# A change to a kernel

A Trainium2 kernel in raw Bass. Each change is traced through the code before it is run; then its result is given, and at the end why.

## The inputs

From the reference program:

~~~python
D_MODEL = 1024
BATCH = 1
SEQ = 256
DEPTH = 2
HEAD_DIM = 64
N_HEADS_A = 4
N_HEADS_B = 4
N_HEADS_C = 4
N_HEADS_D = 4
N_KV_D = 2
DIFF_DIM = HEAD_DIM // 2
IDX_HEADS = 8
IDX_DIM = 64
TOPK_MAX = 256
WINDOW = 128
BLOCK = 128
D_FF = 4 * D_MODEL
D_PLE = 256
ROPE_THETA = 10000.0
EPS = 1e-6
NEG_INF = -1e30
MIX_WIDTH = (N_HEADS_A + N_HEADS_B + N_HEADS_C + N_HEADS_D) * HEAD_DIM
SPLIT_WIDTHS = (
    N_HEADS_A * HEAD_DIM, N_HEADS_A * HEAD_DIM, N_HEADS_A * HEAD_DIM,
    IDX_HEADS * IDX_DIM, IDX_DIM, IDX_HEADS,
    N_HEADS_B * HEAD_DIM, N_HEADS_B * HEAD_DIM, N_HEADS_B * HEAD_DIM,
    N_HEADS_B,
    N_HEADS_C * HEAD_DIM, N_HEADS_C * HEAD_DIM, N_HEADS_C * HEAD_DIM,
    N_HEADS_D * HEAD_DIM, N_KV_D * HEAD_DIM, N_KV_D * HEAD_DIM,
)
D_IN = sum(SPLIT_WIDTHS)
D_MIX = D_MODEL
A_DIM = D_MIX // 4
A_GROUPS = 4
A_CHUNK = 128
B_HEAD_DIM = 128
B_DIM = D_MIX // 2
B_HEADS = B_DIM // B_HEAD_DIM
B_CONV = 4
B_CHUNK = 64
C_HEAD_DIM = 64
C_QBLOCK = 128
def setup_inputs(seed=0):
    out = dict(first_inputs(seed))
    for name, value in second_inputs(seed + 1).items():
        if name != "x":
            out[name + "_2"] = value
    return out
def setup_inputs(seed=0):
    import zlib
    import numpy as np
    out = dict(_drawn_inputs(seed))
    spreads = {}
    factors = {'lambda_q2': 3.304,
     'a_ln_g_2': 25.028,
     'a_ln_b_2': 28.665,
     'a_bs_2': 7.547,
     'b_norm_g_2': 14.982}
    for name, (base, spread) in spreads.items():
        noise = np.random.default_rng([zlib.crc32(name.encode()), seed]).standard_normal(out[name].shape)
        drawn = base * np.exp(spread * noise) if base else spread * noise
        out[name] = __import__('jax').numpy.asarray(drawn.astype(out[name].dtype))
    for name, factor in factors.items():
        out[name] = (out[name] * factor).astype(out[name].dtype)
    return out
~~~

## The kernel

This version passes the check below. Parts that the changes do not touch are left out, as marked.

~~~python
import math
from contextlib import ExitStack
import numpy as np
import concourse.bass as bass
from concourse import mybir
F32 = mybir.dt.float32
F32R = mybir.dt.float32r
I32 = mybir.dt.int32
U32 = mybir.dt.uint32
ALU = mybir.AluOpType
ACT = mybir.ActivationFunctionType
AX_X = mybir.AxisListType.X
P = 128
D = 1024
S = 256
NTB = S // P
KT = D // P
DEPTH = 2
# ... lines 19 to 23 left out
D_FF = 4 * D
# ... lines 25 to 39 left out
NE = 8
N_TAPS = DEPTH * 4 * 12
ALPHA = (2.0 * DEPTH) ** 0.25
R = 5
# ... lines 44 to 49 left out
assert JT * D == KT * HALF and 16 * HALF == (R + H) * SLOT + 2 * KT * S
CT_N = 2 * NE + 2
PIECES = [(0, 512), (512, 512), (1024, HALF - 1024)]
DVE_AHEAD = 3
ACT_AHEAD = 4
def consts():
    i = np.arange(P)
    s_, t_ = i[:, None], i[None, :]
    cols, at = [], {}
    def put(name, a):
        a = np.asarray(a, np.float32).reshape(P, -1)
        at[name] = (sum(c.shape[1] for c in cols), a.shape[1])
        cols.append(a)
    half = HD // 2
    inv = (np.float32(10000.0) ** (-np.arange(half, dtype=np.float32) / np.float32(half))).astype(np.float32)
    inv32 = (np.float32(10000.0) ** (-np.arange(16, dtype=np.float32) / np.float32(16))).astype(np.float32)
    put("ident", np.eye(P))
    put("inv_freq", np.broadcast_to(np.concatenate([inv, inv32])[None], (P, 48)))
    put("one", np.ones((P, 1)))
    put("eps", np.full((P, 1), EPS))
    put("mhalf", np.full((P, 16), -0.5))
    causal = np.where(i[None, :] <= i[:, None], 0.0, BIG)
    put("nm", np.concatenate([np.zeros((P, P)), causal], 1))
    slide = np.where(i[None, :] > i[:, None], 0.0, BIG)
    put("nm_slide", np.concatenate([slide, causal], 1))
    for tb in range(NTB):
        t = tb * P + i[:, None]
        s = np.arange((tb + 1) * P)[None, :]
        n = np.zeros((P, (tb + 1) * P))
        for window, dil in ((128, 1), (512, 4), (2048, 16)):
            n += (s <= t) & ((t - s) % dil == 0) & (t - s <= window)
        put(f"nm_dil{tb}", np.where(n > 0, -np.log(np.maximum(n, 1)), BIG))
    put("upper1", np.concatenate([s_ <= t_, np.ones((P, P))], 1))
    put("before", s_ < t_)
    same = (s_ // CHUNK) == (t_ // CHUNK)
    put("chunk_upper", same & (s_ <= t_))
    put("chunk_ones", same)
    r_, q_ = i[:, None] % CHUNK, np.arange(CHUNK)[None, :]
    put("nm_chunk", np.where(r_ <= q_, 0.0, BIG))
    for l in range(LEVELS):
        b = 1 << l
# ... lines 91 to 96 stand in the diff
    put("cos2", np.concatenate([np.cos(ang), np.cos(ang)], 2).transpose(1, 0, 2))
    put("sin2", np.concatenate([-np.sin(ang), np.sin(ang)], 2).transpose(1, 0, 2))
    return np.ascontiguousarray(np.concatenate(cols, 1)), at
class Signal:
    def __init__(self, sem):
        self.sem, self.made, self.seen = sem, 0, {}
# ... lines 103 to 105 left out
def build(nc, at, n_const, const_d, w, out_d):
    ctx = ExitStack()
    def sb(name, shape, dt=F32):
        return ctx.enter_context(nc.sbuf_tensor(name, shape, dt))
    def sig(name):
        return Signal(ctx.enter_context(nc.semaphore(name)))
    def parts_at(name, base, o, shape):
        return nc.alloc_sbuf_tensor_at(name, shape, F32R, offset=base + 4 * o)
    def padded_to(n):
        at_ = (nc.sbuf_base + 31) // 32 * 32
        if at_ % n:
            sb(f"gap_at_{at_}", [P, -at_ % n // 4])
        assert nc.sbuf_base % n == 0, nc.sbuf_base
        return nc.sbuf_base
    LINE = 1024
    ring_base = padded_to(LINE)
    ring = sb("ring", [P, R, SLOT])
    ring_lo = parts_at("ring_lo", ring_base, 0, [P, R, SLOT])
    ring_hi = sb("ring_hi", [P, H, SLOT], F32R)
    xTh_base = padded_to(LINE)
    xTh = sb("xTh", [P, KT, S], F32R)
    xTl_base = padded_to(LINE)
    xTl = sb("xTl", [P, KT, S], F32R)
    X = sb("X", [P, NTB, D])
    XN = sb("XN", [P, NTB, D])
    VEC = sb("VEC", [P, 2, D])
    ARENA_N = 17472
    arena_base = padded_to(LINE)
    ARENA = sb("ARENA", [P, ARENA_N])
    AT_ = sb("AT_", [P, 8, P])
    RW = sb("RW", [P, KT, NE])
    RWS = sb("RWS", [P, KT, 2 * NE], F32R)
    RWh, RWl = RWS[:, :, 0:NE], RWS[:, :, NE:]
    C = sb("C", [P, n_const])
    COLS = sb("COLS", [P, N_TAPS + 8])
    SM = sb("SM", [P, 900])
# ... lines 142 to 147 stand in the diff
    def c(name):
        o, n = at[name]
        return C[:, o:o + n]
    ident = c("ident")
# ... lines 152 to 178 left out
    def ar(o, n):
        assert o + n <= ARENA_N, (o, n)
        return ARENA[:, o:o + n]
    PROJ = ar(0, NTB * D_IN).rearrange("p (t n) -> p t n", t=NTB)
    o = NTB * D_IN
    QKT = ar(o, 21 * S).rearrange("p (b s) -> p b s", b=21)
    o += 21 * S
    L = ar(o, 2 * 4 * S).rearrange("p (b m s) -> p b m s", b=2, m=4)
# ... lines 187 to 189 left out
    o += 2 * 4 * S
    PT = ar(o, 1024).rearrange("p (k m t) -> p k m t", k=2, m=4)
    o += 1024
    IDR = parts_at("IDR", arena_base, o, [P, P])
    MKC = parts_at("MKC", arena_base, o + 128, [P, 2 * P])
    MKS = parts_at("MKS", arena_base, o + 384, [P, 2 * P])
# ... lines 196 to 198 left out
    MKA = parts_at("MKA", arena_base, o, [P, NTB, S])
    NMA = ar(o, 512).rearrange("p (t s) -> p t s", t=2)
    o += 512
    TAPS = AT_[0:N_TAPS, 6, :]
    ABS = AT_[0:8, 7, :]
    PLE = AT_[:, 0:4, :].rearrange("p (t k) n -> p t (k n)", t=NTB)
    IKD = AT_[:, 0:6, :].rearrange("p (q t) n -> p q t n", q=3)
    LF = sb("LF", [P, NTB, 4])
    GL = sb("GL", [P, NTB, 4])
    BETA = sb("BETA", [P, NTB, 4])
    ROT = sb("ROT", [P, 384])
# ... lines 210 to 217 left out
    hTh = parts_at("hTh", arena_base, 0, [P, 32, S])
    hTl = parts_at("hTl", arena_base, 32 * S, [P, 32, S])
    HB = XN[:, :, :].rearrange("p b (t n) -> p b t n", t=NTB)
    PLETh = parts_at("PLETh", arena_base, 64 * S, [P, 2, S])
    PLETl = parts_at("PLETl", arena_base, 66 * S, [P, 2, S])
    PLR = ar(0, NTB * D).rearrange("p (t n) -> p t n", t=NTB)
# ... lines 224 to 226 left out
    PAD = ar(o2, 12 * (S + 3)).rearrange("p (b s) -> p b s", b=12)
# ... lines 228 to 231 left out
    o2 += 12 * (S + 3)
    CV = ar(o2, 12 * S).rearrange("p (b s) -> p b s", b=12)
    o2 += 12 * S
# ... lines 235 to 247 left out
    AC = AT_[:, 0:4, :].rearrange("p b (i t) -> p (b i) t", i=2)
# ... lines 249 to 251 left out
    QKT2 = nc.alloc_sbuf_tensor_at("QKT2", [P, 4, S], F32, offset=xTh_base)
    PT2 = nc.alloc_sbuf_tensor_at("PT2", [P, 2, 4, P], F32, offset=xTh_base + 4 * 4 * S)
    L2 = nc.alloc_sbuf_tensor_at("L2", [P, 2, 4, S], F32, offset=xTl_base)
    R2A, R2B = XN[:, 0, 256:768], XN[:, 1, 256:768]
    ALN = sb("ALN", [P, 2, 2, 256])
    hT2h = parts_at("hT2h", arena_base, 0, [P, FT2, S])
    hT2l = parts_at("hT2l", arena_base, FT2 * S, [P, FT2, S])
    HS = ar(2 * FT2 * S, 2 * NTB * CH2).rearrange("p (b t n) -> p b t n", b=2, t=NTB)
    HB2 = ar(2 * FT2 * S + 1024, 2 * NTB * CH2).rearrange("p (b t n) -> p b t n", b=2, t=NTB)
# ... lines 261 to 267 stand in the diff
    HBe = ar(2 * FT2 * S + HALF, HALF).rearrange("p (j q) -> p j q", j=JT)
    YBh = parts_at("YBh", arena_base, om + 2560, [P, D])
    YBl = parts_at("YBl", arena_base, 2 * FT2 * S + 2 * HALF + 1024, [P, D])
    xgTh = parts_at("xgTh", arena_base, om + 3584, [P, KT, P])
    xgTl = parts_at("xgTl", arena_base, 2 * FT2 * S + 2 * HALF, [P, KT, P])
    e_raw = nc.alloc_sbuf_tensor_at("e_raw", [P, KT, HALF], F32, offset=ring_base)
    e_lo = parts_at("e_lo", ring_base, 0, [P, KT, HALF])
    e_hi = parts_at("e_hi", ring_base, KT * HALF, [P, KT, HALF])
    RK = ar(om + 4608, NTB * CT_N).rearrange("p (t e) -> p t e", t=NTB)
    CW = ar(om + 4608 + 64, NTB * CT_N).rearrange("p (t e) -> p t e", t=NTB)
    LG = ar(om + 4608 + 192, NTB * NE).rearrange("p (t e) -> p t e", t=NTB)
    SELECTED = ar(om + 4608 + 208, 2 * NTB * NE).rearrange("p (w t e) -> p w t e", w=2, t=NTB)
    SEL, OH = SELECTED[:, 0], SELECTED[:, 1]
    TOPV = ar(om + 4608 + 240, NTB * 8).rearrange("p (t e) -> p t e", t=NTB)
# ... lines 282 to 287 stand in the diff
    x_loaded = [sig("x_loaded0"), sig("x_loaded1")]
    c_loaded = [sig("first_tables_loaded"), sig("tables_loaded")]
    pos_loaded = sig("positions_loaded")
    rows_loaded = sig("rows_loaded")
    loaded = sig("params_loaded")
# ... lines 293 to 310 left out
    dstep, astep, pstep = sig("dve_step"), sig("act_step"), sig("pool_step")
# ... lines 312 to 327 left out
    idx_s, idx_taken = sig("index_dots"), sig("index_dots_taken")
    silu_ready, hb_ready = sig("silu_ready"), sig("hidden_ready")
    out_done = sig("out_written")
    m_flag, f_out, f_r, f_p = sig("overflow_flag"), sig("result_ready"), sig("final_dve"), sig("final_pool")
# ... lines 332 to 338 stand in the diff
    r_ms, r_root = sig("router_norm_moments"), sig("router_norm_roots")
    z_h, z_l, z_s = sig("last_y_high_part"), sig("last_y_low_part"), sig("last_scattered")
    r_g, r_h, r_l = sig("first_gather_half"), sig("first_tokens_high"), sig("first_tokens_low")
    n_use = {"pe": 0, "dve": 0, "act": 0}
# ... lines 343 to 345 left out
    def step(eng, ins, s):
        ins.then_inc(s.sem, 1)
        s.made += 1
        eng.wait_ge(s.sem, s.made)
# ... lines 350 to 375 left out
    for l in range(DEPTH):
# ... lines 377 to 384 left out
    for l in range(DEPTH):
# ... lines 386 to 393 left out
    def floats_of(use):
        return sum(m * D if c0 is None else 4 * m for _, c0, m in use)
    def slot_cols_of(buf, slot, width):
        return buf[:, slot, 0:4 * width].rearrange("p (k n) -> p k n", k=4)
    def slot_rows_of(buf, slot, n):
        return buf[:, slot, 0:n * D].rearrange("p (k n) -> p k n", k=n)
    @block.sync
    def _(sp):
# ... lines 402 to 420 left out
        for tb in range(NTB):
            sp.dma_start(X[:, tb, :], w["x"][0, tb * P:(tb + 1) * P, :]).then_inc(x_loaded[tb].sem, 16)
# ... lines 423 to 435 left out
        def expert(i, e):
            ds = bass.ds(e, 1)
# ... lines 438 to 449 left out
        sp.wait_ge(m_flag.sem, 1)
        over = sp.value_load(FLAG[0:1, 0:1], min_val=0, max_val=1)
# ... lines 452 to 454 left out
        for q, (tb, cs) in enumerate([(0, slice(0, D)), (1, slice(0, D // 2)), (1, slice(D // 2, D))]):
# ... lines 456 to 459 left out
    def maps(kind, j=0):
# ... lines 461 to 469 left out
    UNITS = [(kind, j, tb) for tb in range(NTB) for kind, j in (("c", 0), ("c", 1), ("d", 0), ("b", 0), ("a", 0))]
# ... lines 471 to 496 left out
    def _(pe):
# ... lines 498 to 540 left out
        def cols_tile(slots, j, tb, width, bank, groups=range(4)):
# ... lines 542 to 547 left out
        def rows_tile(slots, m, ah, al, k0, n, tb, out, groups=range(4)):
# ... lines 549 to 558 left out
        def lead(src, ready, part, banks_of, slots_per_half, tail, after_first=None):
            slots = []
# ... lines 561 to 595 left out
        def chunk_cols(width, banks, by):
            banks_free(banks)
            for j in range(2):
                slots = weights()
# ... lines 600 to 606 left out
        def product_rows(ah, al, n_tiles, by, behind, tail):
            banks_free(range(4))
            for t in range(n_tiles - LEAD):
                slots = weights()
# ... lines 611 to 616 left out
            slots = []
# ... lines 618 to 636 left out
        for l in range(DEPTH):
# ... lines 638 to 665 left out
            for i in range(2, 5):
                b = 2 * (i % 2)
                banks_free([b, b + 1])
                for j in range(2):
                    slots = weights()
# ... lines 671 to 699 left out
            def last_columns(j, tb):
                bank = Sp[:, j // 2, :] if tb else G[:, 2 - 2 * (j // 2), :]
# ... lines 702 to 718 left out
            def logits(u):
                kind, j, tb = UNITS[u]
# ... lines 721 to 749 left out
            def values(u):
                kind, j, tb = UNITS[u]
# ... lines 752 to 852 left out
            rows_tile(embed, 2, PLETh, PLETl, 0, 2, 0, Sp).then_inc(pe2a.sem, 1)
# ... lines 854 to 883 left out
        for l in range(DEPTH):
# ... lines 885 to 894 left out
            for q, i in enumerate(SEQ2):
                n0, n1 = IN2_CHUNKS[i]
                b = 2 * (q % 2)
                if 1 <= i <= 3:
                    banks_free([b, b + 1])
                    out = G[:, b:b + 2, :].rearrange("p b (m s) -> p (b m) s", m=2)
                    for j in range(2):
                        sh, sl = weights()
                        wh, wl = slot_cols_of(ring_hi, sh, 512), slot_cols_of(ring_lo, sl, 512)
                        for m in range(4):
                            ms_ = slice(m * P, (m + 1) * P)
                            for k in range(4):
                                first = j == 0 and k == 0
# ... lines 908 to 913 left out
                if i == 5:
                    pe.wait_ge(misc_loaded.sem, 16 * (DEPTH + l + 1))
# ... lines 916 to 1024 left out
            for n in range(2 * NTB):
# ... lines 1026 to 1041 left out
                if half == 1:
                    for h in range(H2):
                        for both in HALVES:
                            last = pe.matmul(Sp[both, tb, h * P:(h + 1) * P], AC[both, tb * 4 + h, :], DT[both, tb * 4 + h, :],
# ... lines 1046 to 1058 left out
            product_tokens(XN, xn_block, ("dve",), lambda: token_transposes(X, 0, x_block))
            if l == 0:
# ... lines 1061 to 1065 left out
                for ch in range(NCH2):
# ... lines 1067 to 1069 left out
                    elif ch == 0:
                        first_cols(X, x_block, [512, 512], ())
# ... lines 1072 to 1074 left out
                product_rows(hT2h, hT2l, FT2 // 2, ("dve",), (lambda: hidden2(NCH2 - 1),), lambda: token_transposes(X, 0, x_block))
# ... lines 1076 to 1093 left out
        token_transposes(X, 1, x_block)
# ... lines 1095 to 1107 left out
        def gather_half(bank, half):
            g4 = G[:, bank, :].rearrange("p (k j) -> p k j", k=4)
            for k in range(4):
                cs = slice((4 * half + k) * P, (4 * half + k + 1) * P)
# ... lines 1112 to 1120 stand in the diff
                pe.matmul(Sp[:, h, :], PmT[:, tb, :], YBh[:, cs], start=True, stop=False)
                last = pe.matmul(Sp[:, h, :], PmT[:, tb, :], YBl[:, cs], start=False, stop=True)
            last.then_inc(m_sc[tb].sem, 1)
        banks_free(range(4))
        pe.wait_ge(m_p.sem, 1)
        gather_half(3, 0).then_inc(r_g.sem, 1)
        gather_half(4, 1).then_inc(m_g.sem, 1)
        assert n_use["pe"] == U0
        def expert_pe(i, first=False):
# ... lines 1130 to 1136 left out
            def hidden_e(hf):
                pe.wait_ge(m_hb.sem, i * 2 + (hf + 1))
                t11 = G[:, 3:6, :].rearrange("p b (q t) -> p (b q) t", q=4)
                for q in range(JT):
                    last = pe.transpose(t11[:, q, :], HBe[:, q, :], ident)
                last.then_inc(m_tf.sem, 1)
            def down_e(hf, c0, c1):
                hi8, lo8 = (a[:, :, :].rearrange("p u n -> p (u n)") for a in (e_hi, e_lo))
                for c_ in range(c0, c1):
# ... lines 1146 to 1149 left out
                    last = product(Sp[:, h, :], hEh[:, kk, :], hEl[:, kk, :], hi8[:, o_:o_ + 512], lo8[:, o_:o_ + 512],
# ... lines 1151 to 1153 left out
            if first:
# ... lines 1155 to 1157 left out
            for j in range(4 * KT):
                if first and j == 4:
# ... lines 1160 to 1164 left out
                columns_e(j)
                if j == 3 and not first:
                    pe.wait_ge(m_y.sem, i)
                    scatter(0)
# ... lines 1169 to 1190 stand in the diff
        pe.wait_ge(m_flag.sem, 1)
        over = pe.value_load(FLAG[0:1, 0:1], min_val=0, max_val=1)
        with pe.If(over > 0):
            with pe.Fori(NE, 2 * NE) as i:
# ... lines 1195 to 1201 stand in the diff
            for tb in range(NTB):
                pe.matmul(G[:, 2 * tb + h, :], PmT[:, tb, :], YBh[:, cs], start=True, stop=False)
                last = pe.matmul(G[:, 2 * tb + h, :], PmT[:, tb, :], YBl[:, cs], start=False, stop=True)
                if h:
                    last.then_inc(z_s.sem, 1)
    @block.scalar
    def _(act):
# ... lines 1209 to 1211 left out
        def high_parts(upto):
            while n_hi[0] < min(upto, U0):
# ... lines 1214 to 1220 left out
                nc.scalar.activation(ring_hi[:, n % H, 0:m], ring[:, n % R, 0:m], ACT.Copy).then_inc(w_hi.sem, 1)
# ... lines 1222 to 1230 left out
        def evac(dst):
            t1()
            n = dst.free_size()
            nc.scalar.activation(dst, T[1][:, 0:n].rearrange("p (k s) -> p k s", k=dst.shape[1]), ACT.Copy).then_inc(t_taken[1].sem, 1)
        def high_evac(i, dst):
            n_x[i] += 1
            act.wait_ge(x_full[i].sem, n_x[i])
            nc.scalar.activation(dst, T[i][:, :].rearrange("p (k s) -> p k s", k=dst.shape[1]), ACT.Copy).then_inc(x_hi[i].sem, 1)
# ... lines 1239 to 1246 left out
        def mean_square(src, tb):
            nc.scalar.activation(XN[:, tb, :], src, ACT.Square, scale=D ** -0.5, accum_out=ssq[:, tb:tb + 1]).then_inc(s_ssq.sem, 1)
# ... lines 1249 to 1253 left out
        def mean_square_of_product(tb, src=G):
            block_sum(tb)
            mean_square(src[:, 2 * tb:2 * tb + 2, :].rearrange("p b n -> p (b n)"), tb)
        def mean_square_of_x(tb):
            act.wait_ge(d2a.sem, d2a.next("act"))
            mean_square(X[:, tb, :], tb)
# ... lines 1260 to 1267 left out
        def heads_evac(dst):
            act.wait_ge(p_full.sem, p_full.next("act"))
            n = dst.free_size()
            nc.scalar.activation(dst, T[0][:, 0:n].rearrange("p (k s) -> p k s", k=dst.shape[1]), ACT.Copy).then_inc(p_taken.sem, 1)
        def exps(u):
            kind, j, tb = UNITS[u]
# ... lines 1274 to 1281 left out
        for l in range(DEPTH):
# ... lines 1283 to 1300 left out
            def dots_taken(r):
# ... lines 1302 to 1304 left out
                nc.scalar.activation(DOT_R, Sp[:, :, :].rearrange("p b n -> p (b n)"), ACT.Relu).then_inc(idx_taken.sem, 1)
# ... lines 1306 to 1392 left out
            nc.scalar.activation(PLR[:, 0, :], Sp[:, :, :].rearrange("p b n -> p (b n)"), ACT.Copy).then_inc(a2pe.sem, 1)
            met(1, 3)
            act.wait_ge(w_used.sem, n_use["act"])
            nc.scalar.activation(PLR[:, 1, :], Sp[:, :, :].rearrange("p b n -> p (b n)"), ACT.Copy).then_inc(a2d.sem, 1)
# ... lines 1397 to 1410 left out
        for l in range(DEPTH):
# ... lines 1412 to 1431 left out
            def accumulated(tb, n):
                act.wait_ge(pe2a.sem, pe2a.next("act"))
                nc.scalar.activation(TTN[:, tb, 0:n], G[:, 2 + tb, 0:n], ACT.Copy).then_inc(a2pe.sem, 1)
            for q, i in enumerate(SEQ2):
# ... lines 1436 to 1450 left out
                elif i <= 3:
                    nc.scalar.activation(PAD[:, 4 * (i - 1) + 2:4 * i, 3:], G[:, b + 1, :].rearrange("p (m s) -> p m s", m=2), ACT.Copy).then_inc(g_act.sem, 1)
                else:
                    o_ = BA2 + (n0 - 2560)
                    nc.scalar.activation(P2[:, 1, o_:o_ + n1 - n0], G[:, b + 1, 0:n1 - n0], ACT.Copy).then_inc(g_act.sem, 1)
# ... lines 1456 to 1490 left out
            nc.scalar.activation(WTs[:, :, :, :], Sp[:, :, :].rearrange("p c (i t) -> p c i t", i=8), ACT.Copy).then_inc(a2pe.sem, 1)
# ... lines 1492 to 1494 left out
            for tb in range(NTB):
                act.wait_ge(o_full.sem, o_full.next("act"))
                for h in range(H2):
                    last = nc.scalar.activation(SQ[:, (4 * tb + h) * P:(4 * tb + h + 1) * P], Sp[:, tb, h * P:(h + 1) * P], ACT.Square,
# ... lines 1499 to 1508 left out
            if l == 0:
                met(0, LEAD)
                block_evac(1)
                for ch in range(NCH2 + 1):
                    if ch < NCH2:
                        full(2)
                        if ch >= 2:
                            act.wait_ge(hb_ready.sem, 8 * DEPTH + ch - 1)
# ... lines 1517 to 1524 left out
        def first_tokens(half):
            if half:
                act.wait_ge(m_g.sem, 1)
            else:
                act.wait_ge(r_g.sem, 1)
            nc.scalar.activation(xgTh[:, 4 * half:4 * half + 4, :], G[:, 3 + half, :].rearrange("p (k j) -> p k j", k=4), ACT.Copy).then_inc(r_h.sem, 1)
        def gather_act(i):
            act.wait_ge(m_g.sem, i + 1)
            nc.scalar.activation(xgTh[:, :, :], G[:, 0:2, :].rearrange("p b (k j) -> p (b k) j", k=4), ACT.Copy).then_inc(m_ga.sem, 1)
        def result(n):
            act.wait_ge(w_used.sem, n * UNITS_E + U0)
            nc.scalar.activation(YBh[:, :], Sp[:, :, :].rearrange("p b n -> p (b n)"), ACT.Copy).then_inc(m_yh.sem, 1)
        def expert_act(i, first=False):
            def high_part(j):
# ... lines 1539 to 1541 left out
                nc.scalar.activation(e_hi[:, u, :], e_raw[:, u, :], ACT.Copy).then_inc(w_hi.sem, 1)
# ... lines 1543 to 1545 left out
            def hidden_e(hf):
                act.wait_ge(m_tf.sem, i * 2 + (hf + 1))
                src = G[:, 3:6, :].rearrange("p b (q t) -> p (b q) t", q=4)[:, 0:JT, :]
                nc.scalar.activation(hEh[:, hf * JT:(hf + 1) * JT, :], src, ACT.Copy).then_inc(m_th.sem, 1)
            for j in range(UNITS_E):
                if j == ACT_AHEAD and not first:
                    act.wait_ge(m_p.sem, i + 1)
                    result(i)
                high_part(j)
                if first and j in (3, 4):
                    first_tokens(j - 3)
                if first and j == KT - 1:
                    act.wait_ge(d2a.sem, d2a.next("act"))
                    nc.scalar.activation(PR[:, :, 0:1], PR[:, :, 0:1], ACT.Exp).then_inc(a2d.sem, 1)
                if j == KT - 1 + ACT_AHEAD:
                    gates(0)
                if j == 2 * KT + 1 + ACT_AHEAD:
                    hidden_e(0)
                if j == 3 * KT - 1 + ACT_AHEAD:
# ... lines 1565 to 1572 stand in the diff
        expert_act(0, True)
        with act.Fori(1, NE) as i:
            expert_act(i)
        act.wait_ge(m_flag.sem, 1)
        over = act.value_load(FLAG[0:1, 0:1], min_val=0, max_val=1)
        with act.If(over > 0):
            with act.Fori(NE, 2 * NE) as i:
                expert_act(i)
        n_all = act.value_load(FLAG[0:1, 1:2], min_val=NE, max_val=2 * NE)
        act.wait_ge(w_used.sem, n_all * UNITS_E + U0)
        for h in range(2):
            nc.scalar.activation(YBh[:, h * 512:(h + 1) * 512], Sp[:, h, :], ACT.Copy).then_inc(z_h.sem, 1)
    TWO_PI = 2 * math.pi
    PI_A = float(np.float32(6.28125))
    PI_B = float(np.float32(TWO_PI - PI_A))
    PI_C = float(np.float32(TWO_PI - PI_A - np.float64(np.float32(TWO_PI - PI_A))))
# ... lines 1589 to 1591 left out
    def _(dve):
# ... lines 1593 to 1595 left out
        def do(ins, s=None):
            step(dve, ins, s or dstep)
# ... lines 1598 to 1645 left out
        def g_tokens(tb, src=G):
            return src[:, 2 * tb:2 * tb + 2, :].rearrange("p b n -> p (b n)")
        def normed_product(tb, gain, src=G):
# ... lines 1649 to 1706 left out
        for l in range(DEPTH):
# ... lines 1708 to 1776 left out
            def maxima(u):
                kind, j, tb = UNITS[u]
# ... lines 1779 to 1786 left out
            def weigh(u):
                kind, j, tb = UNITS[u]
# ... lines 1789 to 1796 left out
            def out(u):
                kind, j, tb = UNITS[u]
# ... lines 1799 to 1922 left out
        for l in range(DEPTH):
# ... lines 1924 to 1967 left out
            for q, i in enumerate(SEQ2):
# ... lines 1969 to 1994 left out
                dve.wait_ge(g_act.sem, DEPTH * G_ACT + l * len(IN2_CHUNKS) + q + 1)
# ... lines 1996 to 2032 left out
                if i == 6:
                    dve.wait_ge(pe2d.sem, pe2d.next("dve"))
                    do(v.tensor_tensor(MC, MC, T[0][:, :].rearrange("p (i t) -> p i t", i=8), ALU.mult), kk_taken)
                    do(v.tensor_tensor(M0, MC, c("level0").unsqueeze(1).to_broadcast([P, 8, CHUNK]), ALU.mult), d2pe)
# ... lines 2037 to 2041 left out
            for lv in range(1, LEVELS):
                for tb in range(NTB):
                    dve.wait_ge(pe2d.sem, pe2d.next("dve"))
                    do(v.tensor_tensor(WC[:, 4 * tb:4 * tb + 4, :], Sp[:, tb, 0:4 * CHUNK].rearrange("p (i t) -> p i t", i=4),
                                       c(f"level{lv}").unsqueeze(1).to_broadcast([P, 4, CHUNK]), ALU.mult), d2pe)
# ... lines 2047 to 2051 left out
                if lv <= NTB:
# ... lines 2053 to 2055 left out
                    do(v.tensor_tensor(KBE[:, cs, :], src, bek8[:, cs].unsqueeze(2).to_broadcast([P, 4, P]), ALU.mult))
                    do(v.tensor_tensor(KD[:, cs, :], src, kds8[:, cs].unsqueeze(2).to_broadcast([P, 4, P]), ALU.mult), t_taken[0])
                if lv == 3:
                    do(v.memset(STATE[0], 0.0))
                    evac(QKT2[:, 0:2, :])
                    dve.wait_ge(g_act.sem, DEPTH * G_ACT + (l + 1) * len(IN2_CHUNKS))
                    z = P2[:, :, Z2:Z2 + 512].rearrange("p t (h e) -> p t h e", h=4)
                    for tb in range(NTB):
                        do(v.tensor_tensor(z[:, tb], z[:, tb], p_bn[:, l, :].unsqueeze(1).to_broadcast([P, 4, P]), ALU.mult))
# ... lines 2065 to 2073 left out
            for n in range(2 * NTB):
# ... lines 2075 to 2077 left out
                if n:
                    dve.wait_ge(pe2d.sem, pe2d.next("dve"))
                    do(v.tensor_tensor(DT[rows, cs, :], VB[rows, cs, :], G[rows, 0, :].rearrange("p (h e) -> p h e", h=4), ALU.subtract), d2pe)
                    if n < 2 * NTB - 1:
                        do(v.tensor_tensor(STATE[(n + 1) % 2], STATE[n % 2], EGL[:, tb, :, half].unsqueeze(2).to_broadcast([P, 4, P]), ALU.mult))
                if n < 2 * NTB - 1:
                    dve.wait_ge(pe2d.sem, pe2d.next("dve"))
                    behind = STATE[(n + 1) % 2]
                    do(v.tensor_tensor(behind, behind, t_state, ALU.add) if n else v.tensor_copy(behind, t_state), d2pe)
# ... lines 2087 to 2089 left out
                if n == 2:
                    gated(0)
            dilated_out(1)
            met(0, 1)
            def route_tables():
# ... lines 2095 to 2100 stand in the diff
            met(4, 0)
            if l == 0:
                post_norm(g_tokens, block_sum, X, d2pe, 2 * DEPTH + 2 * l + 1)
            else:
                post_norm(g_tokens, block_sum, X, d2pe, 2 * DEPTH + 2 * l + 1, r_ms, r_root, route_tables)
            vec_free.append(d2pe.made)
            met(0, LEAD)
            if l == 0:
# ... lines 2109 to 2119 left out
                post_norm(g_tokens, block_sum, X, d2pe, 2 * DEPTH + 2 * l + 2)
                vec_free.append(d2pe.made)
                met(0)
        def route(tb):
            dve.wait_ge(pe2d.sem, pe2d.next("dve"))
            do(v.tensor_reduce(LG[:, tb, :], ROUTE[:, tb, :, :].rearrange("p w e -> p e w"), AX_X, ALU.add))
# ... lines 2126 to 2131 left out
        do(v.tensor_tensor(SELECTED, c("iota")[:, 0:NE].unsqueeze(1).unsqueeze(1).to_broadcast([P, 2, NTB, NE]),
                           IDXF[:, :, 0:2].rearrange("p t w -> p w t").unsqueeze(3).to_broadcast([P, 2, NTB, NE]), ALU.is_equal))
        do(v.tensor_tensor(ANY, SEL, OH, ALU.add), d2pe)
        do(v.tensor_scalar(LG, ANY, -1e6, 1e6, ALU.mult, ALU.add))
        do(v.tensor_tensor(PR[:, :, 0:1], TOPV[:, :, 1:2], TOPV[:, :, 0:1], ALU.subtract), d2a)
        dve.wait_ge(pe2d.sem, pe2d.next("dve"))
# ... lines 2138 to 2144 stand in the diff
        def add_back(i, tb):
            dve.wait_ge(m_sc[tb].sem, i)
            dve.wait_ge(m_acc.sem, i * 2 + (tb + 1))
            v.scalar_tensor_tensor(ACC[:, tb, :], Sp[:, :, :].rearrange("p b n -> p (b n)"), CW[:, tb, bass.ds(i, 1)], ACC[:, tb, :],
                                   ALU.mult, ALU.add).then_inc(m_acc.sem, 1)
        slots(0)
        def overflow():
# ... lines 2152 to 2154 left out
            do(v.tensor_scalar(CNT[:, 2:3], CNT[:, 1:2], float(NE), float(NE), ALU.mult, ALU.add))
            do(v.tensor_copy(FLAG[:, :], CNT[:, 1:3]), m_flag)
            do(v.tensor_scalar(RK[:, :, 8:16], RK[:, :, 0:8], float(P), None, ALU.subtract))
        def token_weights():
            dve.wait_ge(a2d.sem, a2d.next("dve"))
            do(v.tensor_scalar(PR[:, :, 1:2], PR[:, :, 0:1], 1.0, None, ALU.add))
            do(v.reciprocal(PR[:, :, 2:3], PR[:, :, 1:2]))
            do(v.tensor_tensor(PR[:, :, 3:4], PR[:, :, 0:1], PR[:, :, 2:3], ALU.mult))
            for tb in range(NTB):
                do(v.tensor_scalar(CW[:, tb, 1:9], SEL[:, tb, :], PR[:, tb, 2:3], None, ALU.mult))
                do(v.scalar_tensor_tensor(CW[:, tb, 1:9], OH[:, tb, :], PR[:, tb, 3:4], CW[:, tb, 1:9], ALU.mult, ALU.add))
            do(v.tensor_copy(CW[:, :, 9:17], CW[:, :, 1:9]))
        def first_tokens(half):
            dve.wait_ge(r_h.sem, half + 1)
            hs = slice(4 * half, 4 * half + 4)
            v.tensor_tensor(xgTl[:, hs, :], G[:, 3 + half, :].rearrange("p (k j) -> p k j", k=4), xgTh[:, hs, :].bitcast(F32),
# ... lines 2171 to 2176 stand in the diff
                dve.wait_ge(w_hi.sem, i * UNITS_E + (U0 + j + 1))
                v.tensor_tensor(e_lo[:, u, :], e_raw[:, u, :], e_hi[:, u, :].bitcast(F32), ALU.subtract).then_inc(w_lo.sem, 1)
            def gated_e(hf):
                dve.wait_ge(m_silu.sem, i * 2 + (hf + 1))
# ... lines 2181 to 2189 left out
            for j in range(UNITS_E):
                if j == DVE_AHEAD and not first:
# ... lines 2192 to 2194 left out
                if first and j == 0:
                    first_tokens(0)
                if first and j == 2:
                    overflow()
                    first_tokens(1)
                if first and j == 2 * KT - 3:
# ... lines 2201 to 2208 stand in the diff
                    hidden_e(0)
                if j == 4 * KT - 1 + DVE_AHEAD:
# ... lines 2211 to 2218 stand in the diff
        expert_dve(0, True)
        with dve.Fori(1, NE) as i:
            expert_dve(i)
        over = dve.value_load(FLAG[0:1, 0:1], min_val=0, max_val=1)
        with dve.If(over > 0):
            with dve.Fori(NE, 2 * NE) as i:
                expert_dve(i)
        n_all = dve.value_load(FLAG[0:1, 1:2], min_val=NE, max_val=2 * NE)
        dve.wait_ge(m_acc.sem, n_all * 2 + 1)
        for tb in range(NTB):
            do(v.scalar_tensor_tensor(ACC[:, tb, :], X[:, tb, :], ALPHA, ACC[:, tb, :], ALU.mult, ALU.add))
        for h in range(2):
            cs = slice(h * 512, (h + 1) * 512)
            dve.wait_ge(z_h.sem, h + 1)
            v.tensor_tensor(YBl[:, cs], Sp[:, h, :], YBh[:, cs].bitcast(F32), ALU.subtract).then_inc(z_l.sem, 1)
        def added(tb):
            dve.wait_ge(z_s.sem, tb + 1)
            do(v.scalar_tensor_tensor(ACC[:, tb, :], G[:, 2 * tb:2 * tb + 2, :].rearrange("p b n -> p (b n)"), CW[:, tb, bass.ds(n_all, 1)], ACC[:, tb, :],
                                      ALU.mult, ALU.add))
        def finished(tb, cs):
            v.scalar_tensor_tensor(ACC[:, tb, cs], ACC[:, tb, cs], rstd[:, tb:tb + 1], VEC[:, 1, cs], ALU.mult, ALU.add).then_inc(f_out.sem, 1)
        added(0)
        moments(ACC, 0, D, f_r)
        added(1)
        dve.wait_ge(vec_loaded[0].sem, 16 * 4 * DEPTH)
        centred(ACC, 0, VEC[:, 0, :])
        moments(ACC, 1, D, f_r)
        dve.wait_ge(f_p.sem, 1)
        finished(0, slice(0, D))
# ... lines 2248 to 2252 left out
    def _(pool):
# ... lines 2254 to 2258 left out
        def root(tb, src, eps, s):
            step(pool, g.tensor_scalar(ms[:, tb:tb + 1], src, eps, None, ALU.add), pstep)
# ... lines 2261 to 2279 left out
        def rope(x, cos, sin, heads, width, a, b, s=None):
# ... lines 2281 to 2283 left out
            step(pool, g.tensor_tensor(a, xv, cos.unsqueeze(1).to_broadcast([P, heads, width]), ALU.mult), pstep)
# ... lines 2285 to 2297 left out
        for l in range(DEPTH):
# ... lines 2299 to 2306 left out
            def sliding(tb):
                rotated(D_Q, 4, 64, tb)
                rotated(D_K, 2, 64, tb)
                for q, col in enumerate((D_K, D_K + 64)):
                    last = g.tensor_copy(IKD[:, 1 + q, tb, :].rearrange("p (r d) -> p r d", r=2),
                                         PROJ[:, tb, col:col + 64].unsqueeze(1).to_broadcast([P, 2, 64]))
# ... lines 2313 to 2333 left out
            gains(1, *(("norm_pre_mix", l + 1) if l + 1 < DEPTH else ("ln1_b_2", 0)))
            if l == DEPTH - 1:
                load(WSA, w["a_ws_2"][0].rearrange("g t s -> t g s"), misc_loaded)
        for l in range(DEPTH):
# ... lines 2338 to 2344 left out
            for tb in range(NTB):
                pool.wait_ge(o_ms.sem, o_ms.next("pool"))
                cs = slice(4 * tb, 4 * tb + 4)
                step(pool, g.tensor_scalar(ms8[:, cs], ms8[:, cs], 1e-6, None, ALU.add), pstep)
                power(r8[:, cs], ms8[:, cs], 4, o_root)
            for q in range(2):
                gains_loaded(q)
            if l == 0:
                layer_norm()
            else:
                layer_norm(r_ms, r_root)
# ... lines 2356 to 2367 stand in the diff
        "sinks", "w_out", "norm_pre_mix", "norm_post_mix", "norm_pre_mlp", "norm_post_mlp", "w_mlp_up", "w_mlp_down",
        "w_ple_proj", "w_ple_gate", "w_in_2", "conv_w_2", "a_ln_g_2", "a_ln_b_2", "a_ws_2", "a_bs_2", "b_a_log_2",
        "b_dt_bias_2", "b_norm_g_2", "w_out_2", "ln1_g_2", "ln1_b_2", "ln2_g_2", "ln2_b_2", "ffn_w_gate_2", "ffn_w_up_2",
        "ffn_w_down_2", "moe_router_2", "moe_w_gate_2", "moe_w_up_2", "moe_w_down_2"]
def kernel(**inputs):
# ... lines 2373 to 2377 left out
    for name in _INS:
        a = np.ascontiguousarray(inputs[name])
        arrays[f"in_{name}"] = a
        w[name] = nc.dram_tensor(f"in_{name}", a.shape, mybir.dt.from_np(a.dtype), kind="ExternalInput").ap()
    arrays["shape_tables"] = table
    const_d = nc.dram_tensor("shape_tables", table.shape, F32, kind="ExternalInput").ap()
    out_d = nc.dram_tensor("out", (1, S, D), F32, kind="ExternalOutput").ap()
# ... lines 2385 to 2387 left out
~~~

## The check

Each version is built for the chip and then run in the instruction-level simulator with its race detector on. The run must end, and the outputs must be finite and agree with the reference within bounds. A version can fail by a data race, a semaphore race, a deadlock, NaN or inf, wrong values, a read of memory that it has not written, or a refusal by the build. The simulator fills memory that was never written with NaN and refuses most reads of bytes that still belong to an earlier tile.

## Change 1, to the kernel above

~~~diff
--- before.py
+++ after.py
@@ -91,6 +91,8 @@
         s2, t2 = (q_, r_) if l else (r_, q_)
         put(f"level{l}", -1.0 * ((s2 // (2 * b) == t2 // (2 * b)) & ((t2 // b) % 2 == 1) & ((s2 // b) % 2 == 0)))
     put("iota", np.broadcast_to(i[None, :], (P, P)))
+    put("token", np.stack([i + 1, 0 * i, i + P + 1, 0 * i], 1))
+    put("less", np.broadcast_to(np.array([-1.0, -1.0 - P])[None], (P, 2)))
     tok = np.arange(S, dtype=np.float32).reshape(NTB, P)
     inv2 = (np.float32(10000.0) ** (-np.arange(0, HD, 2, dtype=np.float32) / np.float32(HD))).astype(np.float32)
     ang = (tok[:, :, None] * inv2).astype(np.float32).astype(np.float64)
@@ -142,6 +144,9 @@
     POS = sb("POS", [P, NTB], I32)
     IDX = sb("IDX", [P, NTB, 8], U32)
     FLAG = sb("FLAG", [P, 2], I32)
+    TOKEN = sb("TOKEN", [P, NTB, 2], F32R)
+    ROWS = sb("ROWS", [P, 1], U32)
+    rows_d = nc.dram_tensor("rows_of_x", (S, D), F32, kind="Internal").ap()
     G = ctx.enter_context(nc.psum_tensor("G", [P, 6, 512], F32))
     T = [G[:, 4 + i, :] for i in range(2)]
     Sp = ctx.enter_context(nc.psum_tensor("Sp", [P, 2, 512], F32))
@@ -261,7 +266,9 @@
     hEh = parts_at("hEh", arena_base, 0, [P, FT2, P])
     hEl = parts_at("hEl", arena_base, FT2 * P, [P, FT2, P])
     om = 2 * FT2 * P
-    Pm = ar(om, NTB * P).rearrange("p (t j) -> p t j", t=NTB)
+    PmR = parts_at("Pm", arena_base, om, [P, NTB, P])
+    Pm = PmR[:, :, :].bitcast(F32)
+    XG = AT_[:, :, :].rearrange("p k n -> p (k n)")
     PmT = parts_at("PmT", arena_base, om + 256, [P, NTB, P])
     ACC = ar(om + 512, NTB * D).rearrange("p (t n) -> p t n", t=NTB)
     HSe = ar(2 * FT2 * S, HALF)
@@ -282,6 +289,7 @@
     IDXF = ar(om + 4608 + 256, NTB * 8).rearrange("p (t e) -> p t e", t=NTB)
     PR = ar(om + 4608 + 272, NTB * 4).rearrange("p (t e) -> p t e", t=NTB)
     CNT = ar(om + 4608 + 280, 16)
+    SLOTS = ar(om + 4608 + 312, 4)
     ANY = ar(om + 4608 + 296, NTB * NE).rearrange("p (t e) -> p t e", t=NTB)
     ROUTE = G[:, 0:NTB, 0:2 * NE].rearrange("p t (w e) -> p t w e", w=2)
     COUNTS, TOTALS = G[:, 2, 0:2 * NE], G[:, 5, 0:NE]
@@ -332,7 +340,8 @@
     e_slot = [Signal(ctx.enter_context(nc.semaphore(f"e_slot{i}"))) for i in range(KT)]
     m_silu, m_hb = sig("e_silu"), sig("e_hidden")
     m_tf, m_th, m_tt = sig("e_t_full"), sig("e_t_high"), sig("e_t_taken")
-    m_pf, m_pt = sig("e_slots_transposed"), sig("e_slots_taken")
+    m_i, m_t, m_x = sig("e_token_of_slot"), sig("e_token_of_slot_taken"), sig("e_token_rows")
+    x_stored = sig("rows_of_x_stored")
     m_p, m_g, m_gd, m_ga = sig("e_slots"), sig("e_gathered"), sig("e_gather_taken_dve"), sig("e_gather_taken_act")
     m_yh, m_y = sig("e_y_high_part"), sig("e_y_taken")
     m_sc, m_acc = [sig("e_scattered0"), sig("e_scattered1")], sig("tables_cleared_then_e_added")
@@ -1112,9 +1121,15 @@
                 for tb in range(NTB):
                     last = pe.matmul(g4[:, k, :], X[:, tb, cs], Pm[:, tb, :], start=(tb == 0), stop=(tb == 1))
             return last
-        def gather():
-            gather_half(0, 0)
-            gather_half(1, 1).then_inc(m_g.sem, 1)
+        def gather(i):
+            pe.wait_ge(m_x.sem, i * 16)
+            for k in range(KT):
+                last = pe.transpose(G[:, k // 4, (k % 4) * P:(k % 4 + 1) * P], XG[:, k * P:(k + 1) * P], ident)
+            last.then_inc(m_g.sem, 1)
+        def token_of_slot(bank):
+            for tb in range(NTB):
+                last = pe.matmul(Sp[:, bank, 0:2], PmR[:, tb, :], TOKEN[:, tb, :], start=(tb == 0), stop=(tb == 1))
+            last.then_inc(m_i.sem, 1)
         def scatter(tb):
             for h in range(2):
                 cs = slice(h * 512, (h + 1) * 512)
@@ -1169,22 +1184,23 @@
                 if j == KT - 1 and not first:
                     pe.wait_ge(m_acc.sem, 2 * i + 2)
                     scatter(1)
+                if first and j == KT:
+                    token_of_slot(1)
+                if j == KT + 4:
+                    if not first:
+                        pe.wait_ge(m_acc.sem, 2 * i + 3)
+                    pe.wait_ge(m_p.sem, i + 2)
+                    token_of_slot(0)
                 if j == 2 * KT + 1:
                     hidden_e(0)
-            if not first:
-                pe.wait_ge(m_acc.sem, 2 * i + 3)
+            pe.wait_ge(m_t.sem, i + 1)
             down_e(0, 0, 6)
             hidden_e(1)
-            for tb in range(NTB):
-                last = pe.transpose(G[:, 2, tb * P:(tb + 1) * P], Pm[:, tb, :], ident)
-            last.then_inc(m_pf.sem, 1)
             down_e(0, 6, 2 * JT)
             pe.wait_ge(m_tt.sem, i * 2 + 2)
             down_e(1, 0, 8)
-            pe.wait_ge(m_p.sem, i + 2)
-            gather()
+            gather(i + 1)
             down_e(1, 8, 2 * JT)
-            pe.wait_ge(m_pt.sem, i + 1)
         expert_pe(0, True)
         with pe.Fori(1, NE) as i:
             expert_pe(i)
@@ -1195,7 +1211,6 @@
                 expert_pe(i)
         n_all = pe.value_load(FLAG[0:1, 1:2], min_val=NE, max_val=2 * NE)
         pe.wait_ge(m_gd.sem, n_all + 1)
-        pe.wait_ge(m_pt.sem, n_all)
         for h in range(2):
             pe.wait_ge(z_l.sem, h + 1)
             cs = slice(h * 512, (h + 1) * 512)
@@ -1565,8 +1580,6 @@
                     gates(1)
                 if j == 4 * KT + 1 + ACT_AHEAD:
                     hidden_e(1)
-                    act.wait_ge(m_pf.sem, i + 1)
-                    nc.scalar.activation(PmT[:, :, :], G[:, 2, 0:2 * P].rearrange("p (t j) -> p t j", t=2), ACT.Copy).then_inc(m_pt.sem, 1)
                 if j == 5 * KT + 2 + ACT_AHEAD:
                     gather_act(i + 1)
         act.wait_ge(w_used.sem, U0)
@@ -2095,6 +2108,7 @@
                 do(v.memset(ACC, 0.0), m_acc)
                 do(v.memset(RK, 1e6), m_acc)
                 do(v.memset(CW, 0.0), m_acc)
+                do(v.tensor_copy(TOKEN[:, :, :], c("token").rearrange("p (t n) -> p t n", t=NTB)))
             gated(1, lambda: block_evac(0))
             met(0, LEAD)
             block_evac(1)
@@ -2138,7 +2152,7 @@
         do(v.tensor_tensor(RK[:, :, 0:8], LG, COUNTS.rearrange("p (t e) -> p t e", t=2), ALU.add))
         def slots(i):
             for tb in range(NTB):
-                last = v.tensor_scalar(Pm[:, tb, :], c("iota"), RK[:, tb, bass.ds(i, 1)], None, ALU.is_equal)
+                last = v.tensor_scalar(PmR[:, tb, :], c("iota"), RK[:, tb, bass.ds(i, 1)], None, ALU.is_equal)
             last.then_inc(m_p.sem, 1)
         def tokens_low():
             v.tensor_tensor(xgTl[:, :, :], G[:, 0:2, :].rearrange("p b (k j) -> p (b k) j", k=4), xgTh[:, :, :].bitcast(F32), ALU.subtract).then_inc(m_gd.sem, 1)
@@ -2171,6 +2185,12 @@
                             ALU.subtract).then_inc(m_gd.sem if half else r_l.sem, 1)
         def result_low():
             v.tensor_tensor(YBl[:, :], Sp[:, :, :].rearrange("p b n -> p (b n)"), YBh[:, :].bitcast(F32), ALU.subtract).then_inc(m_y.sem, 1)
+        def slots_to_tokens():
+            for tb in range(NTB):
+                do(v.tensor_scalar(PmT[:, tb, :], c("iota"), SLOTS[:, tb:tb + 1], None, ALU.is_equal))
+        def tokens_of_slots():
+            step(dve, v.tensor_tensor(SLOTS[:, 0:2], Sp[:, 0, 0:1].to_broadcast([P, 2]), c("less"), ALU.add), dstep)
+            v.tensor_scalar(ROWS[:, :], SLOTS[:, 0:1], 0.0, None, ALU.max).then_inc(m_t.sem, 1)
         def expert_dve(i, first=False):
             def low_part(j):
                 u = j % KT
@@ -2201,8 +2221,17 @@
                     token_weights()
                 if j == 3 + DVE_AHEAD and not first:
                     add_back(i, 0)
-                if j == KT - 1 + DVE_AHEAD and not first:
-                    add_back(i, 1)
+                if j == KT - 1 + DVE_AHEAD:
+                    if first:
+                        dve.wait_ge(m_i.sem, 1)
+                        do(v.tensor_tensor(SLOTS[:, 0:2], Sp[:, 1, 0:1].to_broadcast([P, 2]), c("less"), ALU.add))
+                    else:
+                        add_back(i, 1)
+                    slots_to_tokens()
+                    slots(i + 1)
+                if j == 2 * KT + DVE_AHEAD - 1:
+                    dve.wait_ge(m_i.sem, i + 2)
+                    tokens_of_slots()
                 if j == 2 * KT - 1 + DVE_AHEAD:
                     gated_e(0)
                 if j == 2 * KT + 1 + DVE_AHEAD:
@@ -2211,8 +2240,6 @@
                     gated_e(1)
                 if j == 4 * KT + 2 + DVE_AHEAD:
                     hidden_e(1)
-                    dve.wait_ge(m_pf.sem, i + 1)
-                    slots(i + 1)
                 if j == 5 * KT + 2 + DVE_AHEAD:
                     dve.wait_ge(m_ga.sem, i + 1)
                     tokens_low()
@@ -2356,12 +2383,27 @@
             if l + 1 < DEPTH:
                 load(WSA, w["a_ws_2"][l + 1].rearrange("g t s -> t g s"), misc_loaded)
             pool.wait_ge(d2pe.sem, vec_free[2 * l])
+            if l == DEPTH - 1:
+                for tb in range(NTB):
+                    pool.dma_start(rows_d[tb * P:(tb + 1) * P, :], X[:, tb, :]).then_inc(x_stored.sem, 16)
             gains(0, "ln2_g_2", l)
             gains(1, "ln2_b_2", l)
             for q in range(2):
                 gains_loaded(q)
             if l == 0:
                 layer_norm()
+        def expert_pool(i):
+            pool.wait_ge(m_t.sem, i + 1)
+            pool.wait_ge(m_g.sem, i + 1)
+            g.indirect_dma_start(XG, None, rows_d, bass.IndirectOffsetOnAxis(ROWS[:, 0:1], 0)).then_inc(m_x.sem, 16)
+        pool.wait_ge(x_stored.sem, 16 * NTB)
+        with pool.Fori(0, NE) as i:
+            expert_pool(i)
+        pool.wait_ge(m_flag.sem, 1)
+        over = pool.value_load(FLAG[0:1, 0:1], min_val=0, max_val=1)
+        with pool.If(over > 0):
+            with pool.Fori(NE, 2 * NE) as i:
+                expert_pool(i)
         layer_norm(f_r, f_p)
     ctx.close()
 _INS = ["x", "p", "positions", "w_in", "b_forget", "lambda_q1", "lambda_k1", "lambda_q2", "lambda_k2", "diff_subln",
~~~

### Trace

1. The hunks in order.
 - `consts` gains "token" (4 columns) and "less" (2 columns).
 - New SBUF TOKEN and ROWS, and a DRAM buffer `rows_d`.
 - Pm becomes an F32 view of PmR (F32R, same bytes). XG is a view of all of AT_.
 - SLOTS sits at om+4608+312, 4 wide.
 - m_pf and m_pt go; m_i, m_t, m_x and x_stored come.
 - PE: `gather(i)` transposes XG into G banks 0 and 1. `token_of_slot(bank)` writes Sp. The Pm transposes into G bank 2 and their waits go.
 - ACT: the PmT copy goes.
 - DVE: a copy into TOKEN; `slots` writes PmR; `slots_to_tokens` and `tokens_of_slots` are added inside `expert_dve`; `slots(i + 1)` moves earlier.
 - Pool: X is stored to `rows_d`, then one indirect DMA per expert.

2. Does SLOTS overlap a neighbour? ANY starts at 296 and holds NTB*NE = 16 floats, so it ends at 312. SLOTS takes 312 to 315. CNT ends at 296. There is no overlap with these neighbours.

3. Is the token arithmetic right? Column 0 of "token" is i+1 for block 0 and i+129 for block 1. The matmul over PmR gives token+1 for a filled slot and 0 for an empty one. "less" then gives token and token-128, so SLOTS[:,0] and SLOTS[:,1] match `iota` only in the right block. An empty slot gives -1 and -129, which match nothing, and ROWS takes max(-1, 0) = 0, a legal row. The gathered row 0 is finite and is scattered nowhere. The values hold.

4. Can the Sp traffic collide? At j = KT+4 = 12 PE waits `m_acc.sem, 2 * i + 3`. Three clears plus two adds per expert make 5 at i = 1, which is 2i+3, so both adds have read Sp. PE then waits `m_t.sem, i + 1` before `down_e(0, 0, 6)`, and m_t follows the DVE read of Sp bank 0. In the first expert bank 1 is read by the DVE at j = 10 before its later m_t increment, so the same wait covers it. The banks are guarded.

5. Can PE and DVE stall each other? DVE at j = 10 writes `slots(i + 1)`, bringing m_p to i+2. PE at j = 12 waits for that. DVE at j = 18 waits m_i ≥ i+2, met by that PE step. For i = 0, PE issues `token_of_slot(1)` at j = 8, and DVE waits m_i ≥ 1 at j = 10. Each wait looks back to an earlier unit on the other engine. No cycle shows.

6. Is the fetch ordered? Pool trip i waits m_t ≥ i+1 and m_g ≥ i+1. The first gather_half pair gives m_g = 1, so trip 0 starts once ROWS is set. PE waits m_x ≥ 16(i+1) before the transposes of XG, the full count the Trainium skill's DMA page asks for. Trip 1's DMA waits m_g ≥ 2, after those transposes. ROWS is rewritten only after m_i of the following expert, which PE issues behind that m_x wait. `rows_d` is read after x_stored reaches 32, both stores in full. The fetch is ordered.

7. Is PmT overwritten while still read? In trip i `add_back(i, 1)` waits `m_sc[1].sem, i`, signalled by the PE's scatter(1), which is the last reader of the old PmT. Pm's reader for the old expert raised m_i, which DVE awaited in the previous trip. Both overwrites follow their readers.

8. The added DVE instructions use `do` and `step(dve, ..., dstep)`. What do those waits compare against inside a loop? `step` reads `ins.then_inc(s.sem, 1)`, `s.made += 1`, `eng.wait_ge(s.sem, s.made)`, where `made` is a Python integer. `with dve.Fori(1, NE) as i:` traces the body once; `bass.ds(i, 1)` and waits such as `i * UNITS_E + (U0 + j + 1)` show that i is a runtime value, and the printed waits in the body scale with it. The new ones do not.

9. Let made be M after expert 0. The traced body holds two `do` calls in `slots_to_tokens` and one step in `tokens_of_slots`, leaving aside any in unseen lines. Their fixed waits are M+1, M+2, M+3.
 - Trip i = 1: the semaphore starts at M and the waits are true ones, ending at M+3.
 - Trip i = 2: it starts at M+3. The wait M+3 after `v.tensor_tensor(SLOTS[:, 0:2], ...)` is already satisfied before that instruction finishes.
 - Trip i = 7: it starts at M+18; all three waits are empty.

10. Does anything else order the SLOTS write before the next line? That is `v.tensor_scalar(ROWS[:, :], SLOTS[:, 0:1], 0.0, None, ALU.max)`, directly behind it, with no other instruction or wait. The Trainium skill's Vector engine page says the pipeline drain does not make a same-engine read after write safe, and that a short result read by the very next op can come back stale. So from i = 2 this is an unordered read after write on SLOTS, on every schedule. In hardware it could fetch the wrong token rows.

11. Does the miscount reach past the loop? After the first loop the semaphore holds M+21, while made stands at M+3, then M+6 after the traced overflow body. The tail's `do(v.scalar_tensor_tensor(ACC[:, tb, :], X...))` therefore waits for M+7, already passed. The ACC additions in `added` and the moments behind them lose their fences as well. This is a second set of the same fault, met later.

12. Could it show as a semaphore race or hang instead? All dstep increments come from DVE in its own order, and every stale wait is too low, never too high. Nothing stalls, and the printed waits do not depend on a competing incrementer. The exposed thing is memory.

13. Weighing: layout, arithmetic, Sp guards and the Pool handshake all close. The fixed dstep counts inside the runtime loop do not. The first certain fault is the SLOTS write against the ROWS read in the second loop trip, with the ACC tail behind it. Wrong values are a consequence that the race detector should precede. The forecast is a data race.

Verdict before the run: it fails with a data race (chance of passing: 8 in 100).

### Result

The version failed with a data race.

~~~text
RaceCondition: Single-core race (core 0)
READ(ARENA) without proper synchronization with prior op WRITE(ARENA) which is DVE instruction #1184, but this READ is only synchronized with DVE instructions through #1177.
Prior Instruction I-15129 : DVE TensorTensor wait:S[e_token_of_slot]>=R[DVE_tmp_15126] out=[dt.float32@ARENA_set+10552:[[17472, 128], [1, 2]]] in=[dt.float32@Sp_set:[[1024, 128], [0, 2]], dt.float32@C_set+2310:[[2568, 128], [1, 2]]] op=AluOpType.add  update:S[dve_step]++1
Current Instruction I-15131 : DVE TensorScalarPtr wait:S[dve_step]>=490 out=[dt.uint32@ROWS_set:[[1, 128], [1, 1]]] in=[dt.float32@ARENA_set+10552:[[17472, 128], [1, 1]], 0] op0=AluOpType.max reverse0=False op1=AluOpType.bypass reverse1=False apply_transpose=False is_tensor_scalar_addr=False is_scalar_tensor_tensor=False is_tensor_tensor_scan=False negate_second_output=False  update:S[e_token_of_slot_taken]++1
~~~

## Trying a fix

Steps 8 to 11 found this. I-15129 is the SLOTS addition, #1184; I-15131 is the ROWS maximum, whose fixed `dve_step` wait, 490, does not order it behind #1184: it is synchronized only through #1177. The repair tried here uses a count growing with `i` and no `dve_step` increments in the loop, for the tail's sake.

~~~diff
--- before.py
+++ after.py
@@ -1194,5 +1194,5 @@
                 if j == 2 * KT + 1:
                     hidden_e(0)
-            pe.wait_ge(m_t.sem, i + 1)
+            pe.wait_ge(m_t.sem, i * 2 + 2)
             down_e(0, 0, 6)
             hidden_e(1)
@@ -2188,7 +2188,8 @@
         def slots_to_tokens():
             for tb in range(NTB):
-                do(v.tensor_scalar(PmT[:, tb, :], c("iota"), SLOTS[:, tb:tb + 1], None, ALU.is_equal))
-        def tokens_of_slots():
-            step(dve, v.tensor_tensor(SLOTS[:, 0:2], Sp[:, 0, 0:1].to_broadcast([P, 2]), c("less"), ALU.add), dstep)
+                v.tensor_scalar(PmT[:, tb, :], c("iota"), SLOTS[:, tb:tb + 1], None, ALU.is_equal)
+        def tokens_of_slots(i):
+            v.tensor_tensor(SLOTS[:, 0:2], Sp[:, 0, 0:1].to_broadcast([P, 2]), c("less"), ALU.add).then_inc(m_t.sem, 1)
+            dve.wait_ge(m_t.sem, i * 2 + 1)
             v.tensor_scalar(ROWS[:, :], SLOTS[:, 0:1], 0.0, None, ALU.max).then_inc(m_t.sem, 1)
         def expert_dve(i, first=False):
@@ -2232,5 +2233,5 @@
                 if j == 2 * KT + DVE_AHEAD - 1:
                     dve.wait_ge(m_i.sem, i + 2)
-                    tokens_of_slots()
+                    tokens_of_slots(i)
                 if j == 2 * KT - 1 + DVE_AHEAD:
                     gated_e(0)
@@ -2394,5 +2395,5 @@
                 layer_norm()
         def expert_pool(i):
-            pool.wait_ge(m_t.sem, i + 1)
+            pool.wait_ge(m_t.sem, i * 2 + 2)
             pool.wait_ge(m_g.sem, i + 1)
             g.indirect_dma_start(XG, None, rows_d, bass.IndirectOffsetOnAxis(ROWS[:, 0:1], 0)).then_inc(m_x.sem, 16)
~~~

`m_t` now rises twice per expert: the DVE waits for 2i+1 before reading SLOTS, and PE and Pool wait for 2i+2. The two PmT writes need no wait of their own, since the `m_p` increment of `slots(i + 1)` follows them in DVE order. With no `dstep` increment in the loops, the tail's counts are exact again. No semaphore is added. The remaining risk is a later fault in the fetch or the tail that the first one hid. Chance of passing: 84 in 100.

The patched version passed the check.

The run confirms that the patched version passes the check as a whole; no hunk was tried alone, and it was not run on a chip. The patch cures the fault: the SLOTS fence grows with `i`. The order through #1177 should not be credited to the wait for 490: that count was reached in an earlier trip, more than 40 DVE instructions back, so the order through #1177 must come from some other wait. It gives up no part of the change, as PE and Pool still wait for the ROWS write. That the tail's counts are exact assumes that the left-out lines of `expert_dve` add no `dstep` in the loops.

## Why change 1 failed

Where a body is traced once under a runtime loop and raises a semaphore that only grows, a wait for a fixed count fences that increment on the first trip alone. For such a wait to fence it on every trip, its count has to grow with the runtime index. That follows from `step` and `Fori` in the code. Before the change no printed line of the looped path called `do` or `step`. The Trainium skill's Vector engine page says the drain does not make a same-engine read after write safe, so a chip could gather wrong rows (not run).

The trace in hindsight. The forecast was right. Steps 8 to 10 decided it. The phrase "with no other instruction or wait" in step 10 holds only with the wait of step 9 set aside, as its opening "anything else" does: that wait stands there and is already met. The three increments per trip, M+18 at the start of i = 7 and M+21 after the loop, recount correctly for the printed calls; steps 9 and 11 rest on left-out lines of `expert_dve` holding no further step. The result settles the pair and the fixed wait, and does not test step 11's tail. The patched version lacks that second fault as far as printed: no `do` or `step` remains in the looped path.

To carry over. When a change puts a helper that waits on a Python-side running count into a body traced once under a runtime loop, work out the semaphore's value on the second trip and check that the wait still fences the instruction just issued.
